# A change to a kernel

A Trainium2 kernel in raw Bass. Each change is traced through the code before it is run; then its result is given, and at the end why.

## The inputs

From the reference program:

~~~python
D_MODEL = 1024
BATCH = 1
SEQ = 512
DEPTH = 2
DEC_BATCH = 8
DEC_SEQ = 1
PAST_LEN = 2048
PAGE_SIZE = 128
N_META = 16
N_HEADS = 8
HEAD_DIM = 64
N_KV_HEADS = 4
GROUP = N_HEADS // N_KV_HEADS
ROT_DIM = HEAD_DIM // 4
ROPE_THETA = 500000.0
ATT_W = N_HEADS * HEAD_DIM
KV_W = N_KV_HEADS * HEAD_DIM
N_IDX_HEADS = 8
IDX_DIM = 64
IDX_ROT_DIM = IDX_DIM // 4
IDX_W_SCALE = (N_IDX_HEADS * IDX_DIM) ** -0.5
TOPK_MAX = 256
QBLOCK = 128
N_REC_HEADS = 4
REC_KEY_DIM = 128
REC_VAL_DIM = 128
REC_W = N_REC_HEADS * REC_KEY_DIM
REC_V = N_REC_HEADS * REC_VAL_DIM
REC_CHUNK = 64
D_FF = -(-8 * D_MODEL // (3 * 256)) * 256
EPS = 1e-6
SPLIT_SIZES = (ATT_W, KV_W, KV_W, N_IDX_HEADS * IDX_DIM, IDX_DIM, N_IDX_HEADS,
               REC_W, REC_W, REC_V, REC_V, D_MODEL, D_MODEL)
D_IN = sum(SPLIT_SIZES)
kernel_name = "meta_dsa_hgrn2_gated_hybrid_step"
_drawn_inputs = setup_inputs
def setup_inputs(seed: int = 0) -> dict:
    key = jax.random.key(seed)
    ks = jax.random.split(key, 24)
    f32 = jnp.float32
    n_pages = PAST_LEN // PAGE_SIZE
    n_pool = (DEC_BATCH * n_pages * 5) // 4
    def nrm(k, shape, scale):
        return jax.random.normal(k, shape, f32) * scale
    def gain(k, shape):
        return 1.0 + 0.01 * jax.random.normal(k, shape, f32)
    page_table = jax.random.permutation(ks[7], n_pool)[:DEC_BATCH * n_pages].reshape(DEC_BATCH, n_pages).astype(jnp.int32)
    return {
        "x_prompt": nrm(ks[0], (BATCH, SEQ, D_MODEL), 1.0),
        "x_sample": nrm(ks[1], (DEC_BATCH, DEC_SEQ, D_MODEL), 1.0),
        "cache_k": nrm(ks[2], (DEPTH, n_pool, PAGE_SIZE, N_KV_HEADS, HEAD_DIM), 1.0),
        "cache_v": nrm(ks[3], (DEPTH, n_pool, PAGE_SIZE, N_KV_HEADS, HEAD_DIM), 1.0),
        "cache_idx_k": nrm(ks[4], (DEPTH, n_pool, PAGE_SIZE, IDX_DIM), 1.0),
        "state_rec": nrm(ks[5], (DEPTH, DEC_BATCH, N_REC_HEADS, REC_KEY_DIM, REC_VAL_DIM), 0.5),
        "page_table": page_table,
        "meta_tokens": nrm(ks[6], (N_META, D_MODEL), 1.0),
        "w_in": nrm(ks[8], (DEPTH, D_MODEL, D_IN), D_MODEL ** -0.5),
        "norm_mix": gain(ks[9], (DEPTH, D_MODEL)),
        "q_norm": gain(ks[10], (DEPTH, HEAD_DIM)),
        "k_norm": gain(ks[11], (DEPTH, HEAD_DIM)),
        "lb_raw": nrm(ks[12], (DEPTH, REC_W), 0.1),
        "rec_norm": gain(ks[13], (DEPTH, REC_VAL_DIM)),
        "w_pa": nrm(ks[14], (DEPTH, ATT_W, D_MODEL), ATT_W ** -0.5),
        "w_pb": nrm(ks[15], (DEPTH, REC_V, D_MODEL), REC_V ** -0.5),
        "w_o": nrm(ks[16], (DEPTH, D_MODEL, D_MODEL), D_MODEL ** -0.5),
        "norm_ffn": gain(ks[17], (DEPTH, D_MODEL)),
        "w_gu": nrm(ks[18], (DEPTH, D_MODEL, 2 * D_FF), D_MODEL ** -0.5),
        "w_down": nrm(ks[19], (DEPTH, D_FF, D_MODEL), D_FF ** -0.5),
    }
def setup_inputs(seed=0):
    import zlib
    import numpy as np
    out = dict(_drawn_inputs(seed))
    spreads = {}
    factors = {'norm_mix': 4.014, 'q_norm': 8.0, 'k_norm': 5.218, 'rec_norm': 8.0, 'norm_ffn': 4.936}
    for name, (base, spread) in spreads.items():
        noise = np.random.default_rng([zlib.crc32(name.encode()), seed]).standard_normal(out[name].shape)
        drawn = base * np.exp(spread * noise) if base else spread * noise
        out[name] = __import__('jax').numpy.asarray(drawn.astype(out[name].dtype))
    for name, factor in factors.items():
        out[name] = (out[name] * factor).astype(out[name].dtype)
    return out
~~~

## The kernel

This version passes the check below. Parts that the changes do not touch are left out, as marked.

~~~python
def constants():
    import numpy as np
    P, T, TP = 128, 536, 528
    parts, where, at = [], {}, 0
    def add(name, a):
        nonlocal at
        full = np.zeros((P, a.shape[1]), np.float32)
        full[: a.shape[0]] = a
        where[name] = (at, a.shape[0], a.shape[1])
        parts.append(full)
        at += a.shape[1]
    i = np.arange(P)
# ... lines 13 to 54 left out
def build(nc, t, out):
# ... lines 56 to 60 left out
    ds = bass.ds
    P = 128
    DEPTH, DM, DFF = 2, 1024, 2816
    NP, NB = 512, 8
    META = 16
    TP = NP + META
    T = TP + NB
    HT = T // 2
    KT = DM // P
    NPOOL, PAGE, PAGES, PAST = 160, 128, 16, 2048
    TOPK_P, TOPK_S = 128, 256
    EPS, NEG, PICKED = 1e-6, -1e30, -3e38
    IDX_SCALE = (8 * 64) ** -0.5
    ATT_SCALE = 64 ** -0.5
    TILES = [(128 * j, min(128, TP - 128 * j)) for j in range(5)]
# ... lines 76 to 89 stand in the diff
    items = ["norm1", ("rope", 12)]
    items += [("rope", n) for n in (8, 9, 10, 11)]
    order = [4, 5, 0, 1, 2, 3]
# ... lines 93 to 130 left out
    with ctx:
# ... lines 132 to 136 left out
        normed = sb("normed", [P, 2, KT, T], f32r)
# ... lines 138 to 158 left out
        enough = sb("enough", [P, 1], u8)
        counts = pick_cols[:, 1:3]
# ... lines 161 to 186 left out
        def place(name, shape, offset, dt=f32):
            n = 1
            for d in shape[1:]:
                n *= d
            n *= 1 if dt == u8 else 4
            assert offset + n <= size, (name, offset + n, size)
            return nc.alloc_sbuf_tensor_at(name, shape, dt, offset=base + offset)
        TB = T * 4
        A = place("proj_att", [P, 13, T], 0)
        PB0 = 29248
        B = place("proj_rec", [P, 16, T], PB0)
# ... lines 198 to 206 left out
        o_v = o
# ... lines 208 to 223 left out
        std = place("std", [P, T], o_v + 2 * TB)
        tmp = place("tmp", [P, 2, T], o_v + 3 * TB)
        rec_std = [std[:, :], tmp[:, 0, :]]
        rope = place("rope", [P, 2, T], o_v + 5 * TB)
        relu = place("relu", [P, 2, TP], o_v + 5 * TB)
        X1 = place("X1", [P, 4, TP], 0)
        K = place("K", [P, 4, T], 4 * TB)
# ... lines 231 to 236 stand in the diff
        decayed = place("decayed", [P, 2, 512], o_tok + 8 * TB + 10240)
        v_s = place("v_s", [NB, 512], o_tok + 8 * TB + 14336)
        k_s = place("k_s", [NB, 512], 8 * TB + 4 * TP * 4)
        o_A = o_tok + 16 * TB
        Asc = place("Asc", [P, 4, 512], o_A)
# ... lines 242 to 248 stand in the diff
        act_f = place("act_f", [P, T], 25 * TB)
        x_rows = place("x_rows", [P, 5, DM], 0)
        y_rows = place("y_rows", [P, 2, DM], 12 * TB)
# ... lines 252 to 257 stand in the diff
            return ap.rearrange("p (a b) -> p a b", a=2)
        def C(name, rows=None):
            at, r, c = where[name]
            return cst[0:(rows or r), at:at + c]
        raw_ready = [sem(f"raw_ready{i}") for i in range(4)]
        hi_done, lo_done = sem("hi_done"), sem("lo_done")
        unit_done = sem("unit_done")
        taken = [sem(f"taken{i}") for i in range(2)]
# ... lines 266 to 269 left out
        S = {n: sem(n) for n in (
            "vector_order scalar_order gpsimd_order loads_ready x_landed x_ready par_ready squares squares_used "
            "normed_f normed_hi normed_lo qk_squares qk_normed roped dup_landed ki_dup_landed rope_landed "
            "page_rows_ready pages_gathered0 pages_gathered1 index_done dots_done topk bounds_exp x_turned "
            "weights_ready count_ready count_done list_part mask_counts slots_ready flag_ready "
            "masks_ready setup rows_ready k_gathered v_gathered row_mask exps probs att_hi att_lo q_sel_ready "
# ... lines 276 to 282 stand in the diff
        def hold(eng):
            eng.sem_inc(S["held"], 1)
        def slot_of(item):
            return ITEM[item] % 2
        def wait_filled(eng, L, item):
            eng.wait_ge(filled[ITEM[item] % 2], L * (ITEMS // 2) + ITEM[item] // 2 + 1)
            return work[ITEM[item] % 2][:, :]
        def wait_drained(eng, L, item):
            eng.wait_ge(drained[ITEM[item] % 2], L * (ITEMS // 2) + ITEM[item] // 2 + 2)
# ... lines 292 to 302 left out
        def wait_unit(eng, L, u):
            eng.wait_ge(unit_done, L * UNITS + u + 3)
        def take(ins, o):
            ins.then_inc(taken[o % 2], 1)
# ... lines 307 to 314 left out
        def _(sync):
            sync.sem_inc(hi_done, 4)
            sync.sem_inc(lo_done, 4)
            sync.sem_inc(unit_done, 2)
            for i in range(2):
                sync.sem_inc(qk_drained[i], 1)
            sync.sem_inc(S["x_updated"], 1)
            sync.sem_inc(S["state_stored"], 16)
            for i in range(2):
                sync.sem_inc(taken[i], 1)
# ... lines 325 to 344 left out
            with sync.Fori(0, DEPTH) as L:
                def load(u, q, slot, src, kt):
                    sync.wait_ge(hi_done, L * UNITS + u + 1)
                    sync.wait_ge(lo_done, L * UNITS + u + 1)
                    if isinstance(u, int):
                        hold(sync)
                    sync.dma_start(raw[slot][:, 0:kt, :], src).then_inc(raw_ready[slot], 16)
                def cols(w, col, lo=0, kt=KT):
                    return w[ds(L, 1), lo * P:(lo + kt) * P, ds(col, P)].rearrange("l (k p) n -> p (l k) n", p=P)
                first = where["cos"][0]
                sync.wait_ge(S["layer_begun"], L + 1)
# ... lines 356 to 358 left out
                for n, tile in enumerate(A_TILES):
                    load(n, n // 4, n % 4, cols(t["w_in"], tile * P), KT)
                for n in range(13, 16):
                    sync.wait_ge(lo_done, L * UNITS + n + 1)
                    sync.sem_inc(raw_ready[n % 4], 16)
# ... lines 364 to 375 stand in the diff
                for dst, lo, n in ((kp, 0, 256), (vp, 256, 256), (kip, 512, 64)):
                    d = dst[ds(L, 1), 0, :, :].rearrange("l t c -> (l t) c")
                    sync.dma_start(d[0:512, :].rearrange("(j p) c -> p j c", p=P), tok[:, 0:4, lo:lo + n])\
# ... lines 379 to 383 left out
                for h in range(4):
# ... lines 385 to 394 left out
                    sync.dma_start(s0[:, h % 2, :, :],
                                   t["state_rec"][ds(L, 1), :, h, :, :].rearrange("l b k v -> k (l b) v"))\
                        .then_inc(S[f"s0_landed{h % 2}"], 16)
                    if h >= 1:
                        store_state(sync, L, h - 1)
                store_state(sync, L, 3)
                wait(sync, "state_ready", L, 20, 20)
# ... lines 402 to 409 stand in the diff
                for part in range(2):
                    n0 = 12 * part
                    with sync.Fori(0, HID[part] // 2) as g:
                        for i in range(4):
                            col = (i % 2) * DFF + (n0 + i // 2) * P
                            load(UG[part] + g * 4 + i, UG[part] // 4 + g, i, cols(t["w_gu"], g * 256 + col), KT)
                    kt = HID[part] // 2
# ... lines 417 to 422 left out
            for j, (r0, n) in enumerate(TILES_ALL):
                sync.wait_ge(S["y_ready"], j + 1)
# ... lines 425 to 432 left out
            sync.wait_ge(S["y_stored0"], 64)
            sync.wait_ge(S["y_stored1"], 32)
# ... lines 435 to 437 left out
        def _(pool):
            pool.wait_ge(S["par_ready"], 1)
            with pool.Fori(0, DEPTH) as L:
                def rest(u, slot, kt):
                    s = slot % 2
                    pool.wait_ge(hi_done, L * UNITS + u + 5)
                    pool.tensor_tensor(w_lo[s][:, 0:kt, :], raw[slot][:, 0:kt, :], w_hi[s][:, 0:kt, :].bitcast(f32),
                                       ALU.subtract).then_inc(lo_done, 1)
# ... lines 446 to 458 left out
                pool.wait_ge(raw_ready[1], L * (UNITS // 4 * 16) + 3 * 16 + 16)
                pool.wait_ge(raw_ready[2], L * (UNITS // 4 * 16) + 3 * 16 + 16)
                pool.wait_ge(raw_ready[3], L * (UNITS // 4 * 16) + 3 * 16 + 16)
                hold(pool)
                pool.drain().then_inc(lo_done, 3)
# ... lines 464 to 466 left out
                for m, n in enumerate((12, 8, 9, 10, 11, *order)):
# ... lines 468 to 471 left out
                    wait_drained(pool, L, ("rope", n))
                    hold(pool)
                    pool.tensor_tensor(A[0:rows, n, :], A[0:rows, n, :], tmp[0:rows, m % 2, :], ALU.add)\
# ... lines 475 to 484 stand in the diff
                    for i in range(16):
                        pool.indirect_dma_start(dst[:, i, :], None, rows,
                                                bass.IndirectOffsetOnAxis(row_idx[:, i:i + 1].bitcast(u32), 0))\
                            .then_inc(S[done], 16)
                wait_filled(pool, L, "sel_pv")
# ... lines 490 to 498 stand in the diff
                for part in range(2):
                    with pool.Fori(0, HID[part] // 2) as g:
                        for i in range(4):
                            rest(UG[part] + g * 4 + i, i, KT)
                    with pool.Fori(0, 4) as g:
# ... lines 504 to 506 left out
        def _(pe):
# ... lines 508 to 520 left out
            with pe.Fori(0, DEPTH) as L:
                def begin(item):
                    pe.wait_ge(drained[slot_of(item)], L * (ITEMS // 2) + ITEM[item] // 2 + 1)
                    return work[slot_of(item)][:, :]
# ... lines 525 to 535 stand in the diff
                            for half in range(2):
                                mm = pe.matmul(acc[o][:, half, 0:HT], w[s][:, k, :],
# ... lines 538 to 544 stand in the diff
                        wait(pe, "squares", L, NORMS * KT, w * KT + k + 1)
                        for half in range(2):
                            mm = pe.matmul(pair(ps)[:, half, :], C("ones"), sq[:, k % 2, half * HT:(half + 1) * HT],
# ... lines 548 to 558 left out
                pe.drain().then_inc(unit_done, 3)
                def rope_item(n):
# ... lines 561 to 563 left out
                    else:
                        pe.wait_ge(taken[0], L * (OUTS // 2) + 8)
                        pe.wait_ge(taken[1], L * (OUTS // 2) + 8)
# ... lines 567 to 628 left out
                wait(pe, "index_done", L, 9, 1)
# ... lines 630 to 632 left out
                for j in range(1, 5):
                    r0, n = TILES[j]
                    for h in range(8):
                        ps = begin(("dots", j, h))
                        hold(pe)
                        p0 = 64 * (h % 2)
                        key = A[0:64, 12, :] if p0 == 0 else ki_dup[64:128, :]
                        for c in range(0, WIDTH[j], 512):
                            w = min(512, WIDTH[j] - c)
# ... lines 642 to 649 stand in the diff
                pe.matmul(ps[:, 0:2], C("page_ones"), counts[:, :], start=True, stop=True)
                mm = pe.matmul(ps[:, 2:4], C("page_before"), counts[:, :], start=True, stop=True)
                finish(mm, "ties")
                ps = begin("starts")
# ... lines 654 to 660 stand in the diff
                def qk(h, j):
                    r0, n = TILES[j]
                    s, step = h % 2, (h // 2) * 5 + j
                    ps = acc[s][:, :, :].rearrange("p a b -> p (a b)")
# ... lines 665 to 683 left out
                def pv(n2, j):
                    r0, n = TILES[j]
                    ps = begin(("pv", n2, j))
                    for s in range(2):
                        h = 2 * n2 + s
                        wait_drained(pe, L, ("turn", h, j))
                        for c in range(j + 1):
                            w = min(P, WIDTH[j] - c * P)
# ... lines 692 to 699 stand in the diff
                for n2 in range(4):
                    for j in range(5):
                        if n2 * 5 + j < 19:
# ... lines 703 to 826 left out
                for c in range(5):
# ... lines 828 to 847 left out
                    if c < 4:
                        rank1(c)
                    if c:
# ... lines 851 to 872 stand in the diff
                with pe.Fori(0, 4) as g:
                    for i in range(2):
                        unit(UO + g * 2 + i, i, KT, merged, 0, i, OO // 2 + g)
                norm("norm2", 1)
                unit(UG[0], 0, KT, normed, 0, 0, OG[0] // 2, fresh=1)
                unit(UG[0] + 1, 1, KT, normed, 0, 1, OG[0] // 2)
                for part in range(2):
# ... lines 880 to 882 left out
                    kt = HID[part] // 2
                    wait(pe, "hid_lo", L, 22, 12 if part == 0 else 22)
                    wait(pe, "hid_hi", L, 22, 12 if part == 0 else 22)
# ... lines 886 to 894 left out
            pe.wait_ge(S["x_updated"], 24 * DEPTH + 1)
# ... lines 896 to 901 left out
        def _(act):
# ... lines 903 to 911 left out
            with act.Fori(0, DEPTH) as L:
                so = Order(act, S["scalar_order"], L, SCA)
                def drain_to(dst, item, func=ACT.Copy, src=None, **kw):
                    ps = wait_filled(act, L, item)
                    act.activation(dst, ps if src is None else src, func, **kw).then_inc(drained[slot_of(item)], 1)
                def norm(item, w):
                    if w == 0:
                        act.wait_ge(S["x_updated"], L * 24 + 1)
                    for k in range(KT):
                        if w == 1:
                            wait(act, "x_updated", L, 24, k + 2)
# ... lines 923 to 927 left out
                    drain_to(halves(std[:, :]), item, ACT.Sqrt, pair(work[slot_of(item)]), scale=1.0 / DM, bias=eps[:, 0:1])
                    for k in range(KT):
                        wait(act, "normed_f", L, NORMS * KT, w * KT + k + 1)
                        act.activation(normed[:, 0, k, :], tmp[:, k % 2, :], ACT.Copy).then_inc(S["normed_hi"], 1)
                def split(u, slot, q, kt=KT):
                    act.wait_ge(raw_ready[slot], L * (UNITS // 4 * 16) + q * 16 + 16)
                    act.wait_ge(unit_done, L * UNITS + u + 1)
                    act.activation(w_hi[slot % 2][:, 0:kt, :], raw[slot][:, 0:kt, :], ACT.Copy).then_inc(hi_done, 1)
# ... lines 936 to 943 left out
                act.drain().then_inc(taken[1], 1)
                act.drain().then_inc(hi_done, 3)
                def qk_square(m):
                    if m == 0:
                        act.wait_ge(taken[0], L * (OUTS // 2) + 8)
                        act.wait_ge(taken[1], L * (OUTS // 2) + 8)
# ... lines 950 to 954 left out
                for m, n in enumerate(order):
                    if m >= 1:
                        wait(act, "qk_normed", L, 6, m)
                    drain_to(halves(std[:, :]), ("sumsq", n), ACT.Sqrt, pair(work[slot_of(("sumsq", n))]),
# ... lines 959 to 966 left out
                drain_to(s_tok[:, :], "sample_tokens", src=work[slot_of("sample_tokens")][0:NB, 0:328])
                for j, (r0, n) in enumerate(TILES_ALL):
                    drain_to(tok[0:n, j, :], ("tokens", j), src=work[slot_of(("tokens", j))][0:n, 0:584])
                drain_to(swapped[:, :, :].rearrange("p a b -> p (a b)"), "swapped", src=work[slot_of("swapped")][:, 0:64])
                drain_to(new_tmp[:, :], "new_key_dots", ACT.Relu, work[slot_of("new_key_dots")][0:NB, 0:64])
# ... lines 972 to 975 left out
                def key_dots(r):
                    if r >= 2:
                        wait(act, "index_done", L, 9, r)
                    drain_to(idx_relu[:, r % 2, :], ("key_dots", r), ACT.Relu)
                key_turn(0)
                for r in range(8):
                    if r < 7:
                        key_turn(r + 1)
# ... lines 984 to 989 stand in the diff
                        m = (j - 1) * 8 + h
                        if m >= 2:
# ... lines 992 to 1004 stand in the diff
                        for s in range(2):
                            e = n2 * 10 + j * 2 + s
# ... lines 1007 to 1009 left out
                        for s in range(2):
                            h = 2 * n2 + s
                            ps = wait_filled(act, L, ("turn", h, j))
                            if j < 4:
                                act.activation(pT[:, s, 0:j + 1, 0:n], ps[:, 0:(j + 1) * P].rearrange("p (c t) -> p c t", t=P),
                                               ACT.Copy).then_inc(drained[slot_of(("turn", h, j))], 1)
                            else:
                                so(act.activation(pT[:, s, 0:4, 0:n], ps[:, 0:512].rearrange("p (c t) -> p c t", t=P)[:, :, 0:n],
                                                  ACT.Copy))
                                act.activation(pT[0:16, s, 4, 0:n], ps[0:16, 512:512 + n], ACT.Copy)\
                                    .then_inc(drained[slot_of(("turn", h, j))], 1)
                        r0 = TILES[j][0]
                        drain_to(A[:, n2, r0:r0 + n], ("pv", n2, j), src=work[slot_of(("pv", n2, j))][:, 0:n])
# ... lines 1023 to 1031 left out
                for h in range(4):
                    wait(act, "forget", L, 9, 2 * h + 2)
                    act.activation(B[:, 4 + h, 0:TP], B[:, 4 + h, 0:TP], ACT.Ln).then_inc(S["log_forget"], 1)
                for n in range(4):
                    wait(act, "att_ready", L, 4, 4)
                    act.wait_ge(S["tok_stored"], L * 144 + 144)
                    act.activation(att_hl[:, 0, n, :], A[:, n, :], ACT.Copy).then_inc(S["att_hi"], 1)
                for lev, hs in enumerate(HALVES):
# ... lines 1040 to 1042 left out
                    if lev < 5:
                        n = TILES[lev][1]
                        drain_to(v_tok[0:n, lev, :], ("v_turn", lev), src=work[slot_of(("v_turn", lev))][0:n, 0:512])
                    elif lev == 5:
                        drain_to(v_s[:, :], "v_sample", src=work[slot_of("v_sample")][0:NB, 0:512])
                    else:
                        drain_to(k_s[:, :], "k_sample", src=work[slot_of("k_sample")][0:NB, 0:512])
# ... lines 1050 to 1054 left out
                act.activation(X1[:, :, :], B[:, 4:8, 0:TP], ACT.Exp).then_inc(S["decay_last"], 1)
                wait(act, "q_decayed", L, 1, 1)
                for c, (r0, n) in enumerate(TILES):
                    for h in range(4):
                        act.activation(X1[:, h, r0:r0 + n], B[:, 4 + h, r0:r0 + n], ACT.Exp, scale=-1.0,
                                       bias=B[:, 4 + h, r0 + n - 1:r0 + n]).then_inc(S["k_exp"], 1)
                for c, (r0, n) in enumerate(TILES):
                    if c >= 2:
                        wait_filled(act, L, ("state", c - 2))
                    drain_to(decayed[0:n, c % 2, :], ("decayed", c), src=work[slot_of(("decayed", c))][0:n, 0:512])
                    ps = work[slot_of(("rec_out", c))][:, 0:512].rearrange("p (h t) -> p h t", t=P)[:, :, 0:n]
                    drain_to(B[:, 8:12, r0:r0 + n], ("rec_out", c), src=ps)
                    if c:
                        drain_to(B[:, 7 + c, TP:T], ("rec_sample", c - 1), src=work[slot_of(("rec_sample", c - 1))][:, 0:NB])
                wait_drained(act, L, ("rec_sample", 3))
                wait_drained(act, L, ("rec_sample", 2))
                def rec_square(h):
                    if h >= 2:
                        wait_filled(act, L, ("rec_sumsq", h - 2))
                    act.activation(sq[:, h % 2, :], B[:, 8 + h, :], ACT.Square).then_inc(S["rec_squares"], 1)
                rec_square(0)
                rec_square(1)
                for h in range(4):
                    if h >= 2:
                        wait(act, "rec_f", L, 4, h - 1)
                    drain_to(halves(rec_std[h % 2]), ("rec_sumsq", h), ACT.Sqrt, pair(work[slot_of(("rec_sumsq", h))]),
# ... lines 1081 to 1107 stand in the diff
                norm("norm2", 1)
                for part in range(2):
                    with act.Fori(0, HID[part] // 2) as g:
                        for e in range(2):
                            i = 2 * e
                            split(UG[part] + g * 4 + i + 2, (i + 2) % 4, UG[part] // 4 + g + (i + 2) // 4)
                            wait_unit(act, L, UG[part] + g * 4 + i)
                            act.activation(halves(silu[:, :]), acc[0][:, :, 0:HT], ACT.Silu).then_inc(taken[0], 1)
                            split(UG[part] + g * 4 + i + 3, (i + 3) % 4, UG[part] // 4 + g + (i + 3) // 4)
                            act.wait_ge(S["act_done"], L * 22 + 12 * part + g * 2 + e + 1)
                            act.activation(hidden[:, 0, ds(g * 2 + e, 1), :].rearrange("p a t -> p (a t)"), act_f[:, :],
                                           ACT.Copy).then_inc(S["hid_hi"], 1)
# ... lines 1120 to 1125 left out
                act.wait_ge(S["act_done"], L * 22 + 22)
            for j, (r0, n) in enumerate(TILES_ALL):
# ... lines 1128 to 1130 left out
                else:
                    act.wait_ge(unit_done, DEPTH * UNITS + 2)
                act.activation(y_rows[0:n, j % 2, :], work[j % 2][0:n, :], ACT.Copy).then_inc(S["y_ready"], 1)
                act.wait_ge(S["y_ready"], j + 1)
                act.sem_inc(drained[j % 2], 1)
        @block.vector
        def _(vec):
            TT, TS, STT = vec.tensor_tensor, vec.tensor_scalar, vec.scalar_tensor_tensor
# ... lines 1139 to 1147 left out
            TS(page_base[:, :], pages_f[:, :], float(PAGE), 1.0, ALU.mult, ALU.add).then_inc(S["masks_ready"], 1)
# ... lines 1149 to 1151 left out
            for l in range(2):
                TT(lb_tmp[:, l, :], raws[:, l, :], lb_tmp[:, 4, :], ALU.subtract).then_inc(S["setup"], 1)
# ... lines 1154 to 1163 left out
            TT(params[:, 0, 19:23], lb_tmp[:, 0, :], lb_tmp[:, 0, :], ALU.subtract).then_inc(S["setup"], 1)
# ... lines 1165 to 1177 left out
            with vec.Fori(0, DEPTH) as L:
# ... lines 1179 to 1190 left out
                def norm(item, w):
# ... lines 1192 to 1194 left out
                    def rest(k):
                        wait(vec, "normed_hi", L, NORMS * KT, w * KT + k + 1)
                        TT(normed[:, 1, k, :], tmp[:, k % 2, :], normed[:, 0, k, :].bitcast(f32), ALU.subtract)\
                            .then_inc(S["normed_lo"], 1)
# ... lines 1199 to 1268 left out
                vec.tensor_reduce(new_score[:, :], new_tmp[:, :], AX.X, ALU.add).then_inc(S["index_done"], 1)
                wait_drained(vec, L, "index_weights")
                for r in range(8):
# ... lines 1272 to 1276 left out
                    vec.tensor_reduce(sc_page[:, r * 16:r * 16 + 16], buf, AX.X, ALU.add).then_inc(S["index_done"], 1)
                ps = wait_filled(vec, L, "new_score")
                drain_ins(TT(sc_page[:, P:P + 1], ps[:, 0:1], C("not_last"), ALU.add), "new_score")
# ... lines 1280 to 1282 left out
                vo(TS(limit[:, :], trial[:, :], 0xFFFFFFFF, None, ALU.bitwise_xor))
                def count_trial():
                    vo.settle()
                    vo(TS(above[:, :], sc_page[:, :], trial[:, 0:1].bitcast(f32), None, ALU.is_ge))
                    vo.settle()
# ... lines 1288 to 1294 stand in the diff
                    if m < 31:
                        vo.settle()
                        vo(TS(trial[:, :], limit[:, :], 1 << (30 - m), None, ALU.bitwise_xor))
                count_trial()
                for j in range(1, 5):
                    n, w = TILES[j][1], WIDTH[j]
                    dst = sc[0:n, SC_AT[j]:SC_AT[j] + w]
                    for h in range(8):
                        m = (j - 1) * 8 + h
                        wait_drained(vec, L, ("dots", j, h))
# ... lines 1305 to 1323 left out
                vec.tensor_reduce(counts[:, 0:1], above[:, :], AX.X, ALU.add).then_inc(S["mask_counts"], 1)
                vec.tensor_reduce(counts[:, 1:2], equal[:, :], AX.X, ALU.add).then_inc(S["mask_counts"], 1)
# ... lines 1326 to 1333 left out
                drain_ins(TT(ties_left[:, :], ties_left[:, :], ps[:, 3:4], ALU.subtract), "ties")
# ... lines 1335 to 1339 left out
                vec.tensor_reduce(counts[:, 0:1], above[:, :], AX.X, ALU.add).then_inc(S["mask_counts"], 1)
# ... lines 1341 to 1343 left out
                TS(unpicked[:, :], unpicked[:, :], NEG, None, ALU.mult).then_inc(S["flag_ready"], 1)
                hold(vec)
                with vec.Fori(0, 17) as r:
# ... lines 1347 to 1349 left out
                    vec.tensor_copy(lists[:, ds(r * 8, 8)], top8[:, :]).then_inc(S["list_part"], 1)
# ... lines 1351 to 1516 left out
                for lev, hs in enumerate(HALVES):
# ... lines 1518 to 1526 left out
                    TT(xv[:, :, :, hs:], bv[:, :, :, hs:], mid, ALU.subtract).then_inc(S["lev_diff"], 1)
                    TT(xv[:, :, :, 0:hs], mid, bv[:, :, :, 0:hs], ALU.subtract).then_inc(S["lev_diff"], 1)
                    if lev >= 1:
                        level_scores(lev - 1, 0)
                    else:
                        for n in range(4):
                            wait(vec, "att_hi", L, 4, n + 1)
                            TT(att_hl[:, 1, n, :], A[:, n, :], att_hl[:, 0, n, :].bitcast(f32), ALU.subtract)\
                                .then_inc(S["att_lo"], 1)
# ... lines 1536 to 1543 left out
                TT(B[:, 0:4, 0:TP], X1[:, :, :], B[:, 0:4, 0:TP], ALU.mult).then_inc(S["q_decayed"], 1)
# ... lines 1545 to 1554 left out
                for c in range(5):
# ... lines 1556 to 1561 left out
                    vec.drain().then_inc(drained[slot_of(("state", c))], 1)
                    if c < 4:
# ... lines 1564 to 1568 left out
                        vec.drain().then_inc(drained[slot_of(("rank1", c))], 1)
# ... lines 1570 to 1575 left out
                for h in range(4):
# ... lines 1577 to 1579 left out
                    STT(B[:, 8 + h, :], B[:, 12 + h, :], par[:, 18:19], rec_std[h % 2], ALU.mult, ALU.mult)\
                        .then_inc(S["rec_f"], 1)
                for h in range(4):
# ... lines 1583 to 1604 stand in the diff
                        xk = x[:, ds(g * 2 + i, 1), :].rearrange("p a (b c) -> p (a b) c", b=2)
                        TT(xk, acc[i][:, :, 0:HT], xk, ALU.add).then_inc(taken[i], 1)
                        vec.drain().then_inc(S["x_updated"], 1)
                norm("norm2", 1)
                for part in range(2):
                    with vec.Fori(0, HID[part]) as g:
                        wait_unit(vec, L, UG[part] + g * 2 + 1)
                        vec.wait_ge(taken[0], L * (OUTS // 2) + OG[part] // 2 + g + 2)
                        TT(halves(act_f[:, :]), acc[1][:, :, 0:HT], halves(silu[:, :]), ALU.mult).then_inc(taken[1], 1)
                        vec.drain().then_inc(S["act_done"], 1)
                        vec.wait_ge(S["hid_hi"], L * 22 + 12 * part + g + 1)
                        vec.wait_ge(taken[1], L * (OUTS // 2) + OG[part] // 2 + g + 2)
                        TT(hidden[:, 1, ds(g, 1), :].rearrange("p a t -> p (a t)"), act_f[:, :],
                           hidden[:, 0, ds(g, 1), :].rearrange("p a t -> p (a t)").bitcast(f32), ALU.subtract)\
                            .then_inc(S["hid_lo"], 1)
                        vec.wait_ge(S["hid_lo"], L * 22 + 12 * part + g + 1)
                        hold(vec)
                    with vec.Fori(0, 4) as g:
                        for i in range(2):
                            wait_unit(vec, L, UD[part] + g * 4 + 2 * i + 1)
                            xk = x[:, ds(g * 2 + i, 1), :].rearrange("p a (b c) -> p (a b) c", b=2)
                            TT(xk, acc[i][:, :, 0:HT], xk, ALU.add).then_inc(taken[i], 1)
                            vec.drain().then_inc(S["x_updated"], 1)
# ... lines 1628 to 1660 left out
~~~

## The check

Each version is built for the chip and then run in the instruction-level simulator with its race detector on. The run must end, and the outputs must be finite and agree with the reference within bounds. A version can fail by a data race, a semaphore race, a deadlock, NaN or inf, wrong values, a read of memory that it has not written, or a refusal by the build. The simulator fills memory that was never written with NaN and refuses most reads of bytes that still belong to an earlier tile.

## Change 1, to the kernel above

~~~diff
--- before.py
+++ after.py
@@ -76,14 +76,15 @@
     TILES_ALL = TILES[:4] + [(512, 24)]
     WIDTH = [128, 256, 384, 512, 528]
     SC_AT = [0, 0, 256, 640, 1152]
+    COUNT = 1000
     HALVES = [64, 32, 16, 8, 4, 2, 1]
     A_TILES = [12, 8, 9, 10, 11, 4, 5, 6, 7, 0, 1, 2, 3]
-    UA, UB, UM, UO = 0, 16, 32, 64
+    UA, UB, UC, UP, UO = 0, 16, 32, 48, 64
     HID = [12, 10]
     UG = [72, 112]
     UD = [96, 132]
     UNITS = 148
-    OA, OB, OM, OO = 0, 14, 30, 62
+    OA, OB, OC, OP, OO = 0, 14, 30, 46, 62
     OG = [70, 102]
     OD = [94, 122]
     OUTS = 130
@@ -231,6 +232,7 @@
         X0 = place("X0", [P, 4, TP], 8 * TB)
         X = [X0, X1]
         s0 = place("s0", [P, 2, NB, P], 4 * TB)
+        gate_out = place("gate_out", [P, 2, T], o_v + 3 * TB)
         att_hl = place("att_hl", [P, 2, 4, T], o_tok, f32r)
         rec_hl = place("rec_hl", [P, 2, 4, T], o_tok + 8 * TB, f32r)
         v_tok = place("v_tok", [P, 5, 512], o_tok + 8 * TB)
@@ -242,7 +244,7 @@
         Atail = place("Atail", [16, 4, 16], o_A + 8192)
         v_blk = place("v_blk", [NB, NB, P], o_A + 8448)
         merged = place("merged", [P, 2, KT, T], 0, f32r)
-        gate_s = place("gate_s", [P, 2, T], 16 * TB)
+        gate_dram = nc.dram_tensor("gate_scratch", [KT, P, 2, T], f32)
         mix = place("mix", [P, 2, T], 18 * TB)
         hidden = place("hidden", [P, 2, 12, T], 0, f32r)
         silu = place("silu", [P, T], 24 * TB)
@@ -252,6 +254,8 @@
         level_f = place("level_f", [P, 8, P], 12 * TB)
         acc = [ctx.enter_context(nc.psum_tensor(f"acc{i}", [P, 2, 512], f32)) for i in range(2)]
         work = [ctx.enter_context(nc.psum_tensor(f"work{i}", [P, 1024], f32)) for i in range(2)]
+        def gate_in(e):
+            return normed[:, 0, 2 * e:2 * e + 2, :].bitcast(f32)
         def pair(w):
             return w[:, :].rearrange("p (a b) -> p a b", a=2)[:, :, 0:HT]
         def halves(ap):
@@ -276,7 +280,8 @@
             "sel_scores sel_exp sel_probs_ready sel_out att_ready tok_stored "
             "forget scores_cleared log_forget decay_sum lev_diff lev_exp lev_ready q_decayed decay_last k_exp k_decayed state_ready state_stored "
             "v_blk_ready s0_landed0 s0_landed1 s0_ready s0_stored rec_squares rec_f rec_hi rec_lo mixed merged_hi merged_lo "
-            "x_updated act_done hid_hi hid_lo layer_begun held y_ready y_stored0 y_stored1").split()}
+            "x_updated act_done hid_hi hid_lo layer_begun held y_ready y_stored0 y_stored1 "
+            "gate_spilled0 gate_spilled1 gate_back0 gate_back1").split()}
         NORMS = 2
         def wait(eng, name, L, per, n):
             eng.wait_ge(S[name], L * per + n)
@@ -364,12 +369,23 @@
                 with sync.Fori(0, 4) as g:
                     for i in range(4):
                         load(UB + g * 4 + i, UB // 4 + g, i, cols(t["w_in"], 1608 + g * 512 + i * P), KT)
-                def load_merge(g):
-                    load(UM + g * 4, UM // 4 + g, 0, cols(t["w_in"], 3656 + g * P), KT)
-                    load(UM + g * 4 + 1, UM // 4 + g, 1, cols(t["w_in"], 4680 + g * P), KT)
-                    load(UM + g * 4 + 2, UM // 4 + g, 2, cols(t["w_pa"], g * P, 0, 4), 4)
-                    load(UM + g * 4 + 3, UM // 4 + g, 3, cols(t["w_pb"], g * P, 0, 4), 4)
-                load_merge(0)
+                with sync.Fori(0, 4) as g:
+                    for i in range(4):
+                        load(UC + g * 4 + i, UC // 4 + g, i,
+                             cols(t["w_in"], g * 256 + 3656 + (i % 2) * 1024 + (i // 2) * P), KT)
+                def load_pair(g):
+                    for i in range(4):
+                        load(UP + g * 4 + i, UP // 4 + g, i,
+                             cols(t["w_pb"] if i % 2 else t["w_pa"], g * 256 + (i // 2) * P, 0, 4), 4)
+                def gates_back(g, e):
+                    sync.dma_start(gate_in(e), gate_dram[ds(g * 2 + e, 1), :, :, :].rearrange("g p a t -> (g p) a t"))\
+                        .then_inc(S[f"gate_back{e}"], 16)
+                load_pair(0)
+                for e in range(2):
+                    sync.wait_ge(S[f"gate_spilled{e}"], L * 128 + 128)
+                hold(sync)
+                for e in range(2):
+                    gates_back(0, e)
                 wait_drained(sync, L, ("tokens", 4))
                 wait_drained(sync, L, ("tokens", 3))
                 kp, vp, kip, ksm, vsm, kism = out[2], out[3], out[4], out[6], out[7], out[8]
@@ -402,8 +418,12 @@
                 sync.dma_start(out[5][ds(L, 1), 0, :, :, :].rearrange("l h k v -> k (l h) v"), state[:, :, :])\
                     .then_inc(S["state_stored"], 16)
                 hold(sync)
-                with sync.Fori(1, KT) as g:
-                    load_merge(g)
+                with sync.Fori(1, KT // 2) as g:
+                    load_pair(g)
+                    for e in range(2):
+                        sync.wait_ge(S["mixed"], L * 8 + g * 2 + e - 1)
+                        hold(sync)
+                        gates_back(g, e)
                 with sync.Fori(0, 2) as g:
                     for i in range(4):
                         load(UO + g * 4 + i, UO // 4 + g, i, cols(t["w_o"], g * 512 + i * P), KT)
@@ -475,10 +495,13 @@
                         .then_inc(S["roped"], 1)
                 gather_pages(2)
                 gather_pages(3)
-                with pool.Fori(0, 4) as g:
+                with pool.Fori(0, 8) as g:
                     for i in range(4):
                         rest(UB + g * 4 + i, i, KT)
                 wait(pool, "rows_ready", L, 2, 1)
+                hold(pool)
+                pool.wait_ge(S["gate_spilled0"], L * 128 + 128)
+                pool.wait_ge(S["gate_spilled1"], L * 128 + 128)
                 hold(pool)
                 for src, dst, done in ((t["cache_k"], k_sel, "k_gathered"), (t["cache_v"], v_sel, "v_gathered")):
                     rows = src.rearrange("l g s n d -> (l g s) (n d)")
@@ -490,9 +513,9 @@
                 hold(pool)
                 pool.memset(Asc[:, :, :], 0.0).then_inc(S["scores_cleared"], 1)
                 pool.memset(Atail[:, :, :], 0.0).then_inc(S["scores_cleared"], 1)
-                with pool.Fori(0, KT) as g:
+                with pool.Fori(0, 4) as g:
                     for i in range(4):
-                        rest(UM + g * 4 + i, i, KT if i < 2 else 4)
+                        rest(UP + g * 4 + i, i, 4)
                 with pool.Fori(0, 2) as g:
                     for i in range(4):
                         rest(UO + g * 4 + i, i, KT)
@@ -525,11 +548,14 @@
                 def finish(mm, item):
                     mm.then_inc(filled[slot_of(item)], 1)
                 def unit(u, s, kt, mov, k0, o, q, start=True, stop=True, fresh=None):
-                    pe.wait_ge(lo_done, L * UNITS + u + 5)
-                    if start:
-                        pe.wait_ge(taken[o], L * (OUTS // 2) + q + 1)
-                    n = 0
-                    for k in range(kt):
+                    unit_part(u, s, 0, kt, kt, mov, k0, o, q, start, stop, fresh)
+                def unit_part(u, s, k_at, k_end, kt, mov, k0, o, q, start=True, stop=True, fresh=None):
+                    if k_at == 0:
+                        pe.wait_ge(lo_done, L * UNITS + u + 5)
+                        if start:
+                            pe.wait_ge(taken[o], L * (OUTS // 2) + q + 1)
+                    n = 3 * k_at
+                    for k in range(k_at, k_end):
                         if fresh is not None:
                             wait(pe, "normed_lo", L, NORMS * KT, fresh * KT + k + 1)
                         for w, part in ((w_hi, 0), (w_hi, 1), (w_lo, 0)):
@@ -538,7 +564,8 @@
                                                mov[:, part, k0 + k, half * HT:(half + 1) * HT],
                                                start=start and n == 0, stop=stop and n == 3 * kt - 1)
                             n += 1
-                    mm.then_inc(unit_done, 1)
+                    if k_end == kt:
+                        mm.then_inc(unit_done, 1)
                 def norm(item, w):
                     ps = begin(item)
                     for k in range(KT):
@@ -642,8 +669,11 @@
                             mm = pe.matmul(ps[0:n, c:c + w], A[p0:p0 + 64, 8 + h // 2, r0:r0 + n], key[:, c:c + w],
                                            start=True, stop=True)
                         finish(mm, ("dots", j, h))
-                        wait(pe, "count_ready", L, 32, (j - 1) * 8 + h + 1)
-                        pe.matmul(acc[0][:, 0, 500:501], C("page_ones"), counts[:, 0:1], start=True, stop=True)\
+                        m = (j - 1) * 8 + h
+                        unit_part(UB + m // 4, m // 4 % 2, m % 4 * 2, m % 4 * 2 + 2, KT, normed, 0, m // 4 % 2,
+                                  OB // 2 + m // 8)
+                        wait(pe, "count_ready", L, 32, m + 1)
+                        pe.matmul(ps[:, COUNT:COUNT + 1], C("page_ones"), counts[:, 0:1], start=True, stop=True)\
                             .then_inc(S["count_done"], 1)
                 ps = begin("ties")
                 wait(pe, "mask_counts", L, 3, 2)
@@ -654,7 +684,7 @@
                 wait(pe, "mask_counts", L, 3, 3)
                 mm = pe.matmul(ps[:, 0:1], C("page_before"), counts[:, 0:1], start=True, stop=True)
                 finish(mm, "starts")
-                with pe.Fori(0, 8) as g:
+                with pe.Fori(4, 16) as g:
                     for i in range(2):
                         unit(UB + g * 2 + i, i, KT, normed, 0, i, OB // 2 + g)
                 pe.wait_ge(S["dup_landed"], L * 64 + 64)
@@ -692,8 +722,8 @@
                             mm = pe.matmul(ps[64 * s:64 * s + 64, 0:n], tok[0:w, c, 256 + n2 * 64:320 + n2 * 64],
                                            pT[0:w, s, c, 0:n], start=c == 0, stop=c == j)
                     finish(mm, ("pv", n2, j))
-                pe.wait_ge(taken[0], L * (OUTS // 2) + OM // 2 + 1)
-                pe.wait_ge(taken[1], L * (OUTS // 2) + OM // 2 + 1)
+                pe.wait_ge(taken[0], L * (OUTS // 2) + OP // 2 + 1)
+                pe.wait_ge(taken[1], L * (OUTS // 2) + OP // 2 + 1)
                 hold(pe)
                 qk(0, 0)
                 qk(1, 0)
@@ -851,22 +881,18 @@
                         rec_sample(c - 1)
                 for h in range(4):
                     sumsq_item(("rec_sumsq", h), h + 1, 4, "ones", h % 2, "rec_squares")
-                    if h in (1, 2):
+                    if h == 1:
+                        wait(pe, "att_hi", L, 4, 4)
+                        wait(pe, "att_lo", L, 4, 4)
                         hold(pe)
-                        unit(UM + h - 1, h - 1, KT, normed, 0, h - 1, OM // 2)
-                wait(pe, "att_hi", L, 4, 4)
-                wait(pe, "att_lo", L, 4, 4)
-                hold(pe)
-                unit(UM + 2, 0, 4, att_hl, 0, 0, OM // 2 + 1)
+                        unit(UP, 0, 4, att_hl, 0, 0, OP // 2)
                 wait(pe, "rec_hi", L, 4, 4)
                 wait(pe, "rec_lo", L, 4, 4)
                 hold(pe)
-                unit(UM + 3, 1, 4, rec_hl, 0, 1, OM // 2 + 1)
+                unit(UP + 1, 1, 4, rec_hl, 0, 1, OP // 2)
                 with pe.Fori(1, KT) as g:
-                    unit(UM + g * 4, 0, KT, normed, 0, 0, OM // 2 + g * 2)
-                    unit(UM + g * 4 + 1, 1, KT, normed, 0, 1, OM // 2 + g * 2)
-                    unit(UM + g * 4 + 2, 0, 4, att_hl, 0, 0, OM // 2 + g * 2 + 1)
-                    unit(UM + g * 4 + 3, 1, 4, rec_hl, 0, 1, OM // 2 + g * 2 + 1)
+                    unit(UP + g * 2, 0, 4, att_hl, 0, 0, OP // 2 + g)
+                    unit(UP + g * 2 + 1, 1, 4, rec_hl, 0, 1, OP // 2 + g)
                 wait(pe, "merged_hi", L, 8, 8)
                 wait(pe, "merged_lo", L, 8, 8)
                 hold(pe)
@@ -984,6 +1010,13 @@
                     key_dots(r)
                 split(UB, 0, UB // 4)
                 split(UB + 1, 1, UB // 4)
+                def rec_unit(n):
+                    split(UB + n + 2, (n + 2) % 4, (UB + n + 2) // 4)
+                    wait_unit(act, L, UB + n)
+                    if n == 0:
+                        wait(act, "index_done", L, 9, 9)
+                    take(act.activation(halves(B[:, n, :]), acc[n % 2][:, :, 0:HT],
+                                        (ACT.Silu, ACT.Sigmoid, ACT.Copy, ACT.Silu)[n // 4]), OB + n)
                 for j in range(1, 5):
                     n = TILES[j][1]
                     for h in range(8):
@@ -992,13 +1025,22 @@
                             wait(act, "dots_done", L, 32, m - 1)
                         w = WIDTH[j]
                         drain_to(relu_buf(m, n, w), ("dots", j, h), ACT.Relu, work[slot_of(("dots", j, h))][0:n, 0:w])
-                wait(act, "index_done", L, 9, 9)
-                for kind, func in enumerate((ACT.Silu, ACT.Sigmoid, ACT.Copy, ACT.Silu)):
-                    for i in range(4):
-                        n = kind * 4 + i
-                        split(UB + n + 2, (n + 2) % 4, (UB + n + 2) // 4)
-                        wait_unit(act, L, UB + n)
-                        take(act.activation(halves(B[:, n, :]), acc[n % 2][:, :, 0:HT], func), OB + n)
+                        if m >= 4 and m % 4 == 0:
+                            rec_unit(m // 4 - 1)
+                for n in range(7, 16):
+                    rec_unit(n)
+                def spill_gate(n):
+                    act.wait_ge(taken[n % 2], L * (OUTS // 2) + OC // 2 + n // 2 + 2)
+                    hold(act)
+                    act.dma_start(gate_dram[n // 2, :, n % 2, :], gate_out[:, n % 2, :])\
+                        .then_inc(S[f"gate_spilled{n % 2}"], 16)
+                for n in range(16):
+                    split(UC + n + 2, (n + 2) % 4, (UC + n + 2) // 4, KT if n < 14 else 4)
+                    wait_unit(act, L, UC + n)
+                    if n >= 2:
+                        act.wait_ge(S[f"gate_spilled{n % 2}"], L * 128 + 16 * (n // 2))
+                    take(act.activation(halves(gate_out[:, n % 2, :]), acc[n % 2][:, :, 0:HT], ACT.Sigmoid), OC + n)
+                    spill_gate(n)
                 for n2 in range(4):
                     for j in range(5):
                         n, w = TILES[j][1], WIDTH[j]
@@ -1081,27 +1123,26 @@
                              scale=1.0 / P, bias=eps[:, 0:1])
                     if h < 2:
                         rec_square(h + 2)
-                def gates(g):
+                def merged_high(g, e):
                     for i in range(2):
-                        split(UM + g * 4 + i + 2, i + 2, UM // 4 + g, 4)
-                        wait_unit(act, L, UM + g * 4 + i)
-                        act.activation(halves(gate_s[:, i, :]), acc[i][:, :, 0:HT], ACT.Sigmoid).then_inc(taken[i], 1)
-                def merged_high(g):
-                    for i in range(2):
-                        split(UM + g * 4 + i + 4, i, UM // 4 + g + 1)
-                    act.wait_ge(S["mixed"], L * 8 + g + 1)
-                    act.activation(merged[:, 0, ds(g, 1), :].rearrange("p a t -> p (a t)"), mix[:, 0, :], ACT.Copy)\
+                        split(UP + g * 4 + 2 * e + i + 2, (2 * e + i + 2) % 4, UP // 4 + g + (2 * e + 2) // 4,
+                              4 if e == 0 else merge_next)
+                    act.wait_ge(S["mixed"], L * 8 + g * 2 + e + 1)
+                    act.activation(merged[:, 0, ds(g * 2 + e, 1), :].rearrange("p a t -> p (a t)"), mix[:, 0, :], ACT.Copy)\
                         .then_inc(S["merged_hi"], 1)
-                gates(0)
                 for h in range(4):
                     wait(act, "rec_f", L, 4, h + 1)
                     act.activation(rec_hl[:, 0, h, :], B[:, 8 + h, :], ACT.Copy).then_inc(S["rec_hi"], 1)
                 wait(act, "rec_lo", L, 4, 4)
                 act.wait_ge(S["s0_stored"], L * 64 + 64)
-                merged_high(0)
-                with act.Fori(1, KT) as g:
-                    gates(g)
-                    merged_high(g)
+                hold(act)
+                merge_next = 4
+                with act.Fori(0, KT // 2 - 1) as g:
+                    for e in range(2):
+                        merged_high(g, e)
+                merge_next = KT
+                for e in range(2):
+                    merged_high(KT // 2 - 1, e)
                 with act.Fori(0, 2) as g:
                     for i in range(4):
                         split(UO + g * 4 + i + 2, (i + 2) % 4, UO // 4 + g + (i + 2) // 4)
@@ -1288,7 +1329,8 @@
                     vec.tensor_reduce(counts[:, 0:1], above[:, :], AX.X, ALU.add).then_inc(S["count_ready"], 1)
                 def decide(m):
                     wait(vec, "count_done", L, 32, m + 1)
-                    vo(TS(enough[:, :], acc[0][:, 0, 500:501], TOPK_S - 0.5, None, ALU.is_ge))
+                    vo(TS(enough[:, :], work[slot_of(("dots", m // 8 + 1, m % 8))][:, COUNT:COUNT + 1], TOPK_S - 0.5, None,
+                          ALU.is_ge))
                     vo.settle()
                     hold(vec)
                     vo(vec.copy_predicated(limit[:, :], enough[:, :], trial[:, :]))
@@ -1583,22 +1625,23 @@
                     wait(vec, "rec_hi", L, 4, h + 1)
                     TT(rec_hl[:, 1, h, :], B[:, 8 + h, :], rec_hl[:, 0, h, :].bitcast(f32), ALU.subtract)\
                         .then_inc(S["rec_lo"], 1)
-                with vec.Fori(0, KT) as g:
-                    wait_unit(vec, L, UM + g * 4 + 2)
-                    vec.wait_ge(taken[0], L * (OUTS // 2) + OM // 2 + g * 2 + 2)
-                    TT(halves(mix[:, 0, :]), acc[0][:, :, 0:HT], halves(gate_s[:, 0, :]), ALU.mult).then_inc(taken[0], 1)
-                    wait_unit(vec, L, UM + g * 4 + 3)
-                    vec.wait_ge(taken[1], L * (OUTS // 2) + OM // 2 + g * 2 + 2)
-                    TT(halves(mix[:, 1, :]), acc[1][:, :, 0:HT], halves(gate_s[:, 1, :]), ALU.mult).then_inc(taken[1], 1)
-                    vec.wait_ge(taken[0], L * (OUTS // 2) + OM // 2 + g * 2 + 3)
-                    vec.wait_ge(taken[1], L * (OUTS // 2) + OM // 2 + g * 2 + 3)
-                    TT(mix[:, 0, :], mix[:, 0, :], mix[:, 1, :], ALU.add).then_inc(S["mixed"], 1)
-                    vec.wait_ge(S["merged_hi"], L * 8 + g + 1)
-                    TT(merged[:, 1, ds(g, 1), :].rearrange("p a t -> p (a t)"), mix[:, 0, :],
-                       merged[:, 0, ds(g, 1), :].rearrange("p a t -> p (a t)").bitcast(f32), ALU.subtract)\
-                        .then_inc(S["merged_lo"], 1)
-                    vec.wait_ge(S["merged_lo"], L * 8 + g + 1)
-                    hold(vec)
+                with vec.Fori(0, KT // 2) as g:
+                    for e in range(2):
+                        wait_unit(vec, L, UP + g * 4 + 2 * e)
+                        vec.wait_ge(S[f"gate_back{e}"], L * 64 + g * 16 + 16)
+                        hold(vec)
+                        TT(halves(mix[:, 0, :]), acc[0][:, :, 0:HT], halves(gate_in(e)[:, 0, :]), ALU.mult).then_inc(taken[0], 1)
+                        wait_unit(vec, L, UP + g * 4 + 2 * e + 1)
+                        TT(halves(mix[:, 1, :]), acc[1][:, :, 0:HT], halves(gate_in(e)[:, 1, :]), ALU.mult).then_inc(taken[1], 1)
+                        vec.wait_ge(taken[0], L * (OUTS // 2) + OP // 2 + g * 2 + e + 2)
+                        vec.wait_ge(taken[1], L * (OUTS // 2) + OP // 2 + g * 2 + e + 2)
+                        TT(mix[:, 0, :], mix[:, 0, :], mix[:, 1, :], ALU.add).then_inc(S["mixed"], 1)
+                        vec.wait_ge(S["merged_hi"], L * 8 + g * 2 + e + 1)
+                        TT(merged[:, 1, ds(g * 2 + e, 1), :].rearrange("p a t -> p (a t)"), mix[:, 0, :],
+                           merged[:, 0, ds(g * 2 + e, 1), :].rearrange("p a t -> p (a t)").bitcast(f32), ALU.subtract)\
+                            .then_inc(S["merged_lo"], 1)
+                        vec.wait_ge(S["merged_lo"], L * 8 + g * 2 + e + 1)
+                        hold(vec)
                 with vec.Fori(0, 4) as g:
                     for i in range(2):
                         wait_unit(vec, L, UO + g * 2 + i)
~~~

### Trace

1. The diff, hunk by hunk.
- Constants: `COUNT = 1000`. The merge units `UM`/`OM` split into `UC`/`OC` (gates) and `UP`/`OP` (pa/pb).
- Buffers: `gate_out` at `o_v + 3 * TB`, DRAM `gate_scratch`, and `gate_in` over `normed[:, 0, 0:4, :]`. `gate_s` goes.
- Semaphores: `gate_spilled0/1`, `gate_back0/1`.
- sync: loads for UC, `load_pair`, `gates_back`.
- pool: 8 groups of `rest`, waits on the spills before the gathers, then 4 UP groups.
- PE: `unit_part` inside the dots loop, the count matmul moved into `ps[:, COUNT]`, a `Fori(4, 16)`, UP units at the merge.
- ACT: `rec_unit` inside the dots loop, gate units with spills, a new merge loop.
- vector: `decide` reads `work`, and the merge multiplies by `gate_in`.

2. Unit and output numbers. UB 16..31, UC 32..47, UP 48..63, UO 64: 16 each. Outputs: OB 14..29, OC 30..45, OP 46..61, OO 62. With `taken` seeded to 1, after output OC+n the count is L*65+1+15+n//2+1, which is what `spill_gate` waits for (`OC // 2 + n // 2 + 2`). Before `qk`, `OP // 2 + 1` = 24 = 1+23. The numbering agrees.

3. Weight columns. Unit n = 4g+i takes column 3656 + 256g + 1024(i%2) + 128(i//2), which is 3656 + 128(n//2) + 1024(n%2). The spill goes to `gate_dram[n // 2, :, n % 2, :]`, and readback g,e takes row 2g+e. UP unit 4g+2e+i uses pa/pb column 256g+128e. Gate and product match.

4. Raw slots and splits. At n=14 and 15, `split(UC + n + 2, ..., 4)` handles UP+0 and UP+1 with q=12, and 4 k-tiles were loaded. In `merged_high(g, 1)` the splits are UP+4g+4 and +5, slots 0 and 1, q UP//4+g+1. At g=3 they are UO and UO+1 with `merge_next = KT`, set before the Python call. Pool's `rest` runs 32 units of KT, then 16 of 4. Counts agree.

5. Could the spills race? For n=2, `gate_spilled0 >= 16` precedes the overwrite of `gate_out[:, 0]`; for n=14, 112. One spill per semaphore is in flight, and 8 give 128, the amount awaited by sync and pool. The DMA follows a `taken` wait for its activation. DRAM reads follow all spills. In the next layer, spills follow vector's use of all readbacks through the layer chain. Closed. Some other users of the `o_v` region apart from `tmp`, which ended with rope, stand in left-out lines.

6. Does `gate_in` overwrite `normed` while PE reads it? The last reader is UC+15. ACT waits on it, spills it, and sync waits for 128 of each spill before `gates_back(0, e)`. Later readbacks: g=1,e=0 needs `mixed >= L*8+1`, e=1 needs `L*8+2`, g=3,e=1 needs 6 of the layer's 8. Each `mixed` follows both products. Norm2 rewrites `normed` only after `x_updated`. The bytes are safe, and `gate_back` counts 16 per g, 64 per layer.

7. Is there a cycle in the dots loop? m=0 needs `lo_done` for UB+0, split before the loop, and `taken[0] >= 8`, supplied by the A outputs. m=3 finishes UB+0. After draining dots 4, ACT runs `rec_unit(0)`: it splits UB+2 (needs UB+0), waits `index_done` 9 (produced by vector before its loop), and takes. m=8 needs that split and `taken[0] >= 9`. m=28 starts UB+7, split in `rec_unit(5)` after m=24. ACT never waits on a part PE has yet to reach for its own m. After the loop, `Fori(4, 16)` starts at UB+8, q 11 = OB//2+4. No cycle.

8. Merge cycle? `merged_high(0,0)` splits UP+2,3 before waiting `mixed` 1. That needs UP+0,1, issued after `rec_hi`/`rec_lo`, which ACT and vector produce earlier. `load_pair(1)` needs only those splits. At g=3 the UO loads follow `mixed` 6, while ACT's need for UO comes after `mixed` 7. It advances.

9. Accumulation. `n = 3 * k_at` keeps start on k=0 and stop on k=7, and halves use separate banks of `acc`. The count no longer sits in `acc[0]`, so its `start=True` cannot clear the partial sums' bits.

10. The new count location. `work[i]` is [P, 1024] fp32: bank 0 holds columns 0..511, bank 1 columns 512..1023. `COUNT` 1000 is in bank 1. For j=1..3, w is 256, 384, 512, so dots lie in bank 0 only. For j=4, `WIDTH[4]` = 528: the second dots matmul writes columns 512..527, bank 1. PE then calls `finish(mm, ("dots", j, h))`, and ACT may read `work[...][0:n, 0:w]`, n=16, columns 0..527. PE goes on to `unit_part` and then the count matmul into column 1000 of the same slot, all 128 partitions. Is ACT's read ordered before that write?

11. Testing it at m=24. PE waits `count_ready >= L*32+25`. The first `count_trial()` stands before the dots loop and supplies value 1, so 25 belongs to the trial fixed by `decide(23)`; nothing printed ties it to the drain of dots 24. The `unit_part` waits concern UB+6: its split and `taken` come from ACT's `rec_unit(4)`, at m=20. At m=28 the UB+7 split comes after m=24. At other m there is no such wait. PE's next `begin` on the slot is too late. So from m=24 to 31, ACT's read of bank 1, partitions 0..15, and PE's write of bank 1, quadrant 0, have no semaphore between them. The Trainium skill (PSUM) states that engines collide by bank × quadrant even at disjoint columns, and that guarding must be by bank. Before the change the count went to `acc[0]`, idle then.

12. Vector's read in `decide(m)`: it follows `count_done`, and the slot's next bank-1 write at m+2 comes after PE waited `count_ready` m+2 at m+1, which follows `decide(m)`. That side is ordered. Values in column 1000 are not overwritten by the dots.

13. Forecast. Numbering, spill path, readback and waits hold. The one open access is the count matmul against ACT's drain of the 528-wide dots at j=4. Twelve matmuls of `unit_part` stand between, so they may seldom meet in time, but that is not an order. A bank-level detector would report it; an address-level one would not. A data race by PSUM bank is the likelier failure.

Verdict before the run: it fails with a data race (chance of passing: 45 in 100).

### Result

The version failed with a data race.

~~~text
PsumBankConflict: PSUM bank conflict (core 0): PE WRITE(work0) and the earlier Activation READ(work0) both use PSUM bank 5, partitions 0-31, and nothing orders them: the earlier instruction is Activation instruction #130 and engine PE is only synchronized with Activation instructions through #129.
Prior Instruction I-6340 : ACT Activation wait:S[filled0]>=R[Activation_tmp_6337] out=[dt.float32@relu_76_set:[[1056, 16], [1, 528]]] in=[dt.float32@work0_set:[[1024, 16], [1, 528]], 0, 1, 0] func=ActivationFunctionType.Relu  update:S[drained0]++1
Current Instruction I-2952 :  PE Matmult wait:S[count_ready]>=R[PE_tmp_2949] out=[dt.float32@work0_set+1000:[[1024, 128], [1, 1]]] in=[dt.float32@pick_cols_set+1:[[8, 128], [1, 1]], dt.float32@cst_set+776:[[1372, 128], [1, 128]]] start_tensor_calc=True stop_tensor_calc=True tile_size=(128, 128) tile_position=(0, 0)  update:S[count_done]++1
~~~

## Trying a fix

Steps 10 and 11 found it: bank 5 is the second bank of `work0`. Activation #130 reads its 528 columns on 16 partitions; the PE write at `work0_set+1000` waits only on `count_ready`. PE must wait for that item's drain when `j == 4`; moving `COUNT` cannot help.

~~~diff
--- before.py
+++ after.py
@@ -673,4 +673,6 @@
                         unit_part(UB + m // 4, m // 4 % 2, m % 4 * 2, m % 4 * 2 + 2, KT, normed, 0, m // 4 % 2,
                                   OB // 2 + m // 8)
+                        if j == 4:
+                            wait_drained(pe, L, ("dots", j, h))
                         wait(pe, "count_ready", L, 32, m + 1)
                         pe.matmul(ps[:, COUNT:COUNT + 1], C("page_ones"), counts[:, 0:1], start=True, stop=True)\
~~~

The added wait counts this item's own drain, so the activation's read of bank 5 ends before the count matmul, on both slots. No cycle is visible: the drain of item m needs `dots_done` only up to m-1, and the preceding `rec_unit` needs a unit finished before item m. The next drain on the slot comes after the wait. A second fault in the spill and readback path, which this run may not have reached, remains the main risk. Chance of passing: 74 in 100.

The patched version passed the check.

The run confirms that the missing order was PE's count matmul against ACT's drain, and that no further fault shows in the simulator; the patched version was not run on a chip. The patch cures the fault and keeps the whole change. It orders that drain before the count matmul in the eight items of `j == 4` alone. Bank 5 is the bank on the slot of `work0` only; on the other slot it is the second bank of `work1`. Placing the same wait before `unit_part` was not run; by the code it would give the same order, but would hold those matmuls back too.

## Why change 1 failed

The deciding rule is from the Trainium skill's PSUM page: two engines on one bank and quadrant collide even at disjoint columns, so an order is needed per bank and quadrant. Before the change the count went to `acc[0]`, which ACT's drain of the dots does not read. On a chip, an overlap in time raises `PSUM_COLLISION`, and colliding readers mostly get wrong data; whether these two meet was not run.

The trace in hindsight. Steps 10 and 11 decided it. Three details elsewhere are false, and none bears on the failure. Step 8 has UP+0 issued after `rec_hi`/`rec_lo`, but the code issues `unit(UP, 0, 4, att_hl, 0, 0, OP // 2)` at h == 1, after `att_hi` and `att_lo`; of the first two, UP+1 alone follows the waits on `rec_hi` and `rec_lo`. Step 5 says that `tmp` ended with rope, but `rec_std` holds `tmp[:, 0, :]` and norm2 uses `tmp` again, later in the layer than the spills. Step 8 also says that `load_pair(1)` needs only those splits, but `load` waits on `lo_done` as well, which Pool raises in `rest`.

Step 5 also left open the other users of the `o_v` region that stand in left-out lines. Steps 7, 11 and 12 rest on the order of `decide` and `count_trial` inside vector's loop, partly left out. The patched version differs from the failing one by the added wait and passes, so in the simulator the spill region and the cycles examined in steps 7 and 8 show no fault. Step 13's doubt about bank-level detection is settled by the message.

To carry over. When a small result moves into unused columns of a PSUM tile that another engine drains, compare the drain's widest extent with the new write by bank and 32-partition quadrant, and where they share both, find a wait that orders one before the other.
